# A change to a kernel

A Trainium2 kernel in raw Bass. Each change is traced through the code before it is run; then its result is given, and at the end why.

## The inputs

From the reference program:

~~~python
D_MODEL = 1024
BATCH = 1
SEQ = 256
DEPTH = 1
DEC_BATCH = 8
DEC_SEQ = 8
PAST_LEN = 2048
PAGE_SIZE = 128
N_META = 16
HEAD_DIM = 64
A_WIDTH = D_MODEL // 2
A_HEADS = A_WIDTH // HEAD_DIM
B_WIDTH = D_MODEL // 2
B_HEADS = B_WIDTH // HEAD_DIM
W_LORA = 64
A_LORA = 64
G_LORA = 128
A_PROJ = 3 * A_WIDTH + W_LORA + A_LORA + G_LORA
B_PROJ = 3 * B_WIDTH + B_HEADS
P_TOTAL = A_PROJ + B_PROJ + 2 * D_MODEL
N_GROUPS = 4
EXP_PER_GROUP = 8
N_EXPERTS = N_GROUPS * EXP_PER_GROUP
TOP_K_IN_GROUP = 2
EXPERT_FF = D_MODEL // 4
Q_BLOCK = 128
RMS_EPS = 1e-6
GN_EPS = 64e-5
NEG_INF = -1e30
kernel_name = 'rwkv7_fox_gated_hier_moe_step'
~~~

The reference program's inputs, by name, type and shape:

~~~text
x_prompt: float32 [1, 256, 1024]
x_sample: float32 [8, 8, 1024]
cache_k: float32 [1, 160, 128, 8, 64]
cache_v: float32 [1, 160, 128, 8, 64]
cache_logf: float32 [1, 160, 128, 8]
state_rwkv: float32 [1, 8, 8, 64, 64]
state_shift: float32 [1, 8, 1792]
page_table: int32 [8, 16]
meta_tokens: float32 [16, 1024]
ln1_w: float32 [1, 1024]
w_in: float32 [1, 1024, 5384]
rwkv_mu: float32 [1, 1792]
rwkv_w0: float32 [1, 512]
rwkv_w2: float32 [1, 64, 512]
rwkv_a0: float32 [1, 512]
rwkv_a2: float32 [1, 64, 512]
rwkv_g2: float32 [1, 128, 512]
rwkv_k_k: float32 [1, 512]
rwkv_k_a: float32 [1, 512]
rwkv_r_k: float32 [1, 8, 64]
rwkv_lnx_w: float32 [1, 512]
rwkv_lnx_b: float32 [1, 512]
fox_q_norm: float32 [1, 64]
fox_k_norm: float32 [1, 64]
fox_f_bias: float32 [1, 8]
proj_a: float32 [1, 512, 1024]
proj_b: float32 [1, 512, 1024]
w_out: float32 [1, 1024, 1024]
ln2_w: float32 [1, 1024]
router_grp: float32 [1, 1024, 4]
router_exp: float32 [1, 1024, 32]
exp_w1: float32 [1, 32, 1024, 256]
exp_w3: float32 [1, 32, 1024, 256]
exp_w2: float32 [1, 32, 256, 1024]
ln_f: float32 [1024]
~~~

## The kernel

This version passes the check below. Parts that the changes do not touch are left out, as marked.

~~~python
import math
import concourse.bass as bass
from concourse import mybir
from contextlib import ExitStack
DM, SEQ, NMETA, HD = 1024, 256, 16, 64
DB, DS = 8, 8
PAGE, NPAGES = 128, 16
AW = BW = DM // 2
NH = AW // HD
NPAIR = NH // 2
LORA, GL = 64, 128
AP_ = 3 * AW + 2 * LORA + GL
NG, EPG, FF = 4, 8, 256
NE = NG * EPG
LP = NMETA + SEQ
NS = DB * DS
T = LP + NS
P = 128
KT = DM // P
ROWS = [P, P, T - 2 * P]
NT = len(ROWS)
ATILES = AP_ // P
ZC = 1 + LP + DB * (1 + DS)
TW = NT * P
CH = 32
LAST = LP % CH
NCH = LP // CH + 1
DECAY = math.exp(-0.5)
RMS_EPS, GN_EPS, NEG = 1e-6, 64e-5, -1e30
SLOTS, SLOT = 8, 2048
# ... lines 31 to 37 left out
class Chain:
    def __init__(self, eng, sem):
        self.eng, self.sem, self.n, self.at = eng, sem, 0, 0
    def __call__(self, ins):
        ins.then_inc(self.sem, 1)
        self.n += 1
        self.eng.wait_ge(self.sem, self.at + self.n)
# ... lines 45 to 47 left out
class Space:
    def __init__(self, tensor, lo, hi):
        self.t, self.at, self.hi = tensor, lo, hi
    def __call__(self, *shape, parts=P):
        n = math.prod(shape)
        assert self.at + n <= self.hi, (self.at, n, self.hi)
        v = self.t[0:parts, self.at:self.at + n]
        self.at += n
        if len(shape) > 1:
            names = [f"d{i}" for i in range(len(shape))]
            v = v.rearrange(f"p ({' '.join(names)}) -> p {' '.join(names)}",
                            **{a: s for a, s in zip(names[1:], shape[1:])})
        return v
def bc(ap, axis, n):
    shape = list(ap.shape)
    return ap.unsqueeze(axis).broadcast_to(shape[:axis] + [n] + shape[axis:])
def build(nc, A, O):
    f32, i32 = mybir.dt.float32, mybir.dt.int32
    ALU, ACT, AX = mybir.AluOpType, mybir.ActivationFunctionType, mybir.AxisListType
    add, sub, mult, vmax, vmin = ALU.add, ALU.subtract, ALU.mult, ALU.max, ALU.min
    ctx = ExitStack()
    sems = {}
    def S(name):
        if name not in sems:
            sems[name] = nc.alloc_semaphore(name=name)
        return sems[name]
# ... lines 74 to 77 left out
    with ctx:
        NF = 53000
        arena = ctx.enter_context(nc.sbuf_tensor("arena", [P, NF], f32))
        pt_row = ctx.enter_context(nc.sbuf_tensor("pt_row", [1, DB * NPAGES], i32))
        pt_col = ctx.enter_context(nc.sbuf_tensor("pt_col", [P, 1], i32))
        bank = [ctx.enter_context(nc.psum_tensor(f"bank{i}", [P, 512], f32)) for i in range(8)]
        slot = [arena[:, i * SLOT:(i + 1) * SLOT] for i in range(SLOTS)]
        full = [S(f"slot_full{i}") for i in range(SLOTS + 7)]
        keep = Space(arena, SLOTS * SLOT, NF)
        ident = keep(P)
# ... lines 88 to 94 stand in the diff
        half_bc = keep(P)
        small = keep(256)
        mark_x = keep.at
        xnT = keep(KT, T)
        obT = keep(NPAIR, T)
        q_all = keep(DB, NPAIR, 2 * DS)
        knT = keep(NPAIR, NS)
        newmask = keep(DB, NH, DS, parts=DS)
        base = keep.at
        tail = NF - 4 * SLOT
        wslot = slot + [arena[:, base + i * SLOT:base + (i + 1) * SLOT] for i in range(3)]
        wslot += [arena[:, tail + i * SLOT:tail + (i + 1) * SLOT] for i in range(4)]
        assert 3 * SLOT <= ATILES * ZC + NPAIR * T
        ln_row = A["ln_rows"]
        sp1 = Space(arena, base, NF)
        za = sp1(ATILES, ZC)
        zb = sp1(NT, 3 * BW)
        qkT = sp1(2 * NPAIR, T)
        lf = sp1(NT, NH)
        causal01 = sp1(NT, LP)
        addmask = sp1(NT, LP)
        selneg = sp1(NH, P, parts=NH)
        cT = sp1(LP, parts=NH)
        mark1 = sp1.at
        xt = sp1(NT, DM)
        mark_xn = sp1.at
        xn = sp1(NT, DM)
        lnb = sp1(DM)
        prm_rows = sp1(P)
        qkn = sp1(2, HD)
        fb = sp1(NH)
        wf = sp1(KT, NH)
        shift_tm = sp1(AP_, parts=DB)
        cn_tm = sp1(NH)
        cn8 = sp1(DB, NH, parts=DS)
        shift_out = sp1(AP_, parts=1 + DB)
        lft = sp1(4, NT, NH)
        junk = xn
        ss, ms, rt, rstd = (small[:, i * NT:(i + 1) * NT] for i in range(4))
        s16 = [sp1(NT, 2 * NH) for _ in range(4)]
        sq = xt
        spf = Space(arena, mark_xn, mark_xn + NT * DM)
# ... lines 137 to 140 left out
        rep16 = spf(P, parts=NMETA)
        fnm, fsum, frs = (spf(2, 2) for _ in range(3))
        mnm, msum, mrs = (spf(1) for _ in range(3))
        UNITS = [(g, e) for g in range(NPAIR) for e in range(2)]
# ... lines 145 to 151 stand in the diff
            return [sp.value_load(pt_row[0:1, bass.ds(b * NPAGES + 4 * (s % 4) + n, 1)], min_val=0,
                                  max_val=A["ck"].shape[0] - 1) for n in range(4)]
        def load_pages(sp, s, pages):
            src = A["ck"] if s < 4 else A["cv"]
            for n in range(4):
                sp.dma_start(slot[s][:, n * BW:(n + 1) * BW],
                             src[bass.ds(pages[n], 1)].rearrange("a p n -> (a p) n")).then_inc(full[s], 16)
        gates_dram = nc.dram_tensor("gates_dram", (2 * (DM // P), P, T), f32, kind="Internal").ap()
        NGT = 2 * (DM // P)
        GT_PRE, GT_PAIRS = 10, 12
        stage = [arena[:, NF - (2 - i) * T:NF - (1 - i) * T] for i in range(2)]
        def merge_load(n):
            return A["w_proj"][n] if n < 4 else A["w_out"][n - 4]
        def gate_mm(pe, j, b, ks):
            n, a = divmod(j, 2)
            if a == 0 and ks[0] == 0:
                pe.wait_ge(full[n], first_fill[n])
            w = slot[n].rearrange("p (k a n) -> p k a n", k=KT, a=2)
            for k in ks:
                mm = nc.tensor.matmul(bank[b][:, 0:T], w[:, k, a, :], xnT[:, k, :], start=(k == 0), stop=(k == KT - 1))
            return mm
# ... lines 173 to 178 left out
        with nc.Block("proj") as block:
# ... lines 180 to 202 left out
            def _(pool):
                ch = Chain(pool, S("pool_self"))
                def mask(ap, pattern, op, fill, basev, cmul):
                    ch(nc.gpsimd.affine_select(out=ap, in_=ap, compare_op=op, fill=fill, base=basev,
                                               pattern=pattern, channel_multiplier=cmul))
                ch(nc.gpsimd.memset(ident, 0.0))
                mask(ident, [[-1, P]], ALU.not_equal, 1.0, 0, 1)
                ch(nc.gpsimd.memset(ones, 1.0))
                pool.sem_inc(S("ident_ready"), 1)
                ch(nc.gpsimd.memset(za[:, :, 0:1], 0.0))
                ch(nc.gpsimd.memset(selneg, 0.0))
                mask(selneg, [[-1, NH], [0, P]], ALU.not_equal, -1.0, 0, 1)
                for m, fill0 in ((causal01, 1.0), (addmask, 0.0)):
# ... lines 216 to 222 stand in the diff
                        mask(v, [[-w, P // w], [0, w]], ALU.is_ge, 0.0, 0, 1)
                        mask(v, [[w, P // w], [0, w]], ALU.is_ge, 0.0, w - 1, -1)
                    ch(nc.gpsimd.memset(m[0:LAST, 2, 0:LAST], 1.0))
# ... lines 226 to 232 stand in the diff
                mask(cmg, [[DS, P // DS]], ALU.is_ge, 0.0, DS - 1, -1)
# ... lines 234 to 240 stand in the diff
                        ch(nc.gpsimd.tensor_copy(cm4[r], cmg[r, 2 * i + 2:2 * i + 6]))
                ch(nc.gpsimd.memset(tri_tok, 1.0))
                mask(tri_tok, [[1, P]], ALU.is_gt, 0.0, 0, -1)
                ch(nc.gpsimd.memset(headones, 0.0))
                ch(nc.gpsimd.memset(headones[0:HD, 0:HD], 1.0))
                ch(nc.gpsimd.memset(headones[HD:P, HD:P], 1.0))
                ch(nc.gpsimd.memset(half_bc, 0.0))
                for i in range(4):
                    mask(half_bc.rearrange("p (e d) -> p e d", e=2), [[-16, 2], [0, HD]], ALU.not_equal, 1.0, -32 * i, 1)
                ch(nc.gpsimd.memset(newmask, 0.0))
                mask(newmask, [[0, DB], [0, NH], [1, DS]], ALU.is_ge, NEG, 0, -1)
# ... lines 252 to 256 left out
                mask(selm.rearrange("h (a q) -> h a q", q=NMETA), [[-1, NH], [0, NMETA]], ALU.not_equal, -1.0, 0, 1)
                ch(nc.gpsimd.tensor_copy(rep16.rearrange("p (a q) -> p a q", q=NMETA),
                                         bc(ident[0:NMETA, 0:NMETA], 1, NH)))
                pool.wait_ge(S("lf_ready"), 1)
                out = S("out_done")
                for dst, dst_s, src in ((O["lf_p"], O["lf_s"], lf),):
                    nc.gpsimd.dma_start(dst[0:P, :], src[:, 0, :]).then_inc(out, 16)
                    nc.gpsimd.dma_start(dst[P:2 * P, :], src[:, 1, :]).then_inc(out, 16)
                    nc.gpsimd.dma_start(dst[2 * P:LP, :], src[0:NMETA, 2, :]).then_inc(out, 16)
                    nc.gpsimd.dma_start(dst_s, src[NMETA:ROWS[2], 2, :]).then_inc(out, 16)
# ... lines 267 to 271 left out
                ch(nc.gpsimd.tensor_tensor(newmask, newmask, bc(cn8, 3, DS), sub))
                pool.wait_ge(S("qk_ready"), 1)
                for (dst, dst_s), col in (((O["k_p"], O["k_s"]), BW), ((O["v_p"], O["v_s"]), 2 * BW)):
                    c = slice(col, col + BW)
# ... lines 276 to 280 left out
                for e in range(2):
                    r = slice(e * HD, (e + 1) * HD)
# ... lines 283 to 363 left out
            def _(pe):
# ... lines 365 to 486 left out
                for j in range(ATILES):
                    cols = za[:, j, LP:ZC:1 + DS]
# ... lines 489 to 501 left out
            def _(dve):
# ... lines 503 to 540 left out
                nc.vector.tensor_scalar(s16[1], s16[0], 1.0 / HD, RMS_EPS, mult, add).then_inc(S("qk_ms"), 1)
# ... lines 542 to 593 left out
                nc.vector.tensor_reduce(mnm, bank[2][:, 0:LP], AX.X, vmax, negate=True).then_inc(S("mnm_ready"), 1)
# ... lines 595 to 599 left out
                for e in range(2):
                    src = qkT[e * HD:(e + 1) * HD, 0:4, LP:T].rearrange("p g (b t) -> p b g t", b=DB)
# ... lines 602 to 613 left out
        low = Space(arena, base, base + ATILES * ZC)
        gate = sp3(NPAIR, T)
        bonus = sp3(NPAIR, T)
        ar = sp3(5, NPAIR, TW)
        pend = sp3(NPAIR, NCH + DB)
# ... lines 619 to 630 left out
        AL, BE, KA_, RH, VV = range(5)
# ... lines 632 to 637 left out
        with nc.Block("rwkv_pre") as block:
            @block.sync
            def _(sp):
                sp.dma_start(lora, A["lora"]).then_inc(S("lora_in"), 16)
                for j in range(GT_PRE):
                    sp.wait_ge(S("gt_sb"), j + 1)
                    sp.dma_start(gates_dram[j], stage[j % 2]).then_inc(S(f"gt_out{j % 2}"), 16)
# ... lines 645 to 647 left out
                for i in range(2):
                    sp.wait_ge(S(f"gt_out{i}"), 16 * (GT_PRE // 2))
# ... lines 650 to 669 left out
            def _(pe):
                def gate_tile(j):
                    if j >= 2:
                        pe.wait_ge(S("gt_sb"), j - 1)
                    gate_mm(pe, j, 6 + j % 2, range(KT)).then_inc(S("gt_ps"), 1)
# ... lines 675 to 715 left out
            def _(act):
                def gate_out(j):
# ... lines 718 to 720 left out
                    nc.scalar.activation(stage[j % 2], bank[6 + j % 2][:, 0:T], ACT.Copy).then_inc(S("gt_sb"), 1)
# ... lines 722 to 755 left out
                for j in range(5, GT_PRE):
                    gate_out(j)
            @block.vector
            def _(dve):
# ... lines 760 to 781 left out
                for g in range(NPAIR):
                    ch(shifted(g, ar[:, RH, g, 0:T]))
# ... lines 784 to 801 left out
                for g in range(NPAIR):
                    ch(nc.vector.scalar_tensor_tensor(out=pex[:, g, :], in0=ar[:, RH, g, 0:T],
# ... lines 804 to 812 left out
                for g in range(NPAIR):
                    dve.wait_ge(S("bon_ps"), g + 1)
                    ch(nc.vector.tensor_tensor(bonus[:, g, :], bank[(5, 0, 1, 2)[g]][:, 0:T], ar[:, VV, g, 0:T], mult))
                dve.wait_ge(S("pin_ready"), 1)
                ch(nc.vector.tensor_tensor(arT(BE), av, pin, mult))
                ch(nc.vector.tensor_tensor(arT(KA_), kraw, pin, mult))
                dve.wait_ge(S("pex_ready"), 1)
                ch(nc.vector.tensor_tensor(arT(AL), kkr, pex, mult))
                dve.wait_ge(S("p_ready"), 1)
                ch(nc.vector.tensor_tensor(arT(RH), arT(RH), cs, mult))
                ch(nc.vector.tensor_copy(pend[:, :, 0:NCH - 1], cs[:, :, CH - 1:LP:CH]))
                ch(nc.vector.tensor_copy(pend[:, :, NCH - 1:NCH], cs[:, :, LP - 1:LP]))
                ch(nc.vector.tensor_copy(pend[:, :, NCH:], cs[:, :, LP + DS - 1:T:DS]))
        retire()
        assert low.at == base
# ... lines 828 to 834 stand in the diff
        v_tm, be_tm, ke_tm = (sp4(NPAIR, NT, P) for _ in range(3))
        mark_qb = sp4.at
# ... lines 837 to 855 stand in the diff
            return slice(j * P + CH * i, j * P + CH * i + CH)
        def chunk(c):
            return c // 4, (strips[c % 4] if c < NCH - 1 else slice(0, LAST)), slice(CH * c, min(CH * c + CH, LP))
        SLOTS_OF = ((0, 2, 0), (0, 4, 2), (2, 4, 6))
        assert LP - 2 * P == LAST and NCH == 9
        with nc.Block("rwkv_pairs") as block:
            @block.sync
            def _(sp):
                for g in range(NPAIR):
                    for b in range(DB):
                        sp.dma_start(stin[hs[b % 2], g, b // 2, :].rearrange("p (h k) -> p h k", h=2),
                                     A["state"][b, 2 * g:2 * g + 2].rearrange("h v k -> v h k"))\
                            .then_inc(S(f"w_state{g}"), 16)
                for g in range(NPAIR):
                    sp.wait_ge(S("w_so_sb"), g + 1)
                    for b in range(DB):
                        sp.dma_start(O["rw_s"][b, 2 * g:2 * g + 2].rearrange("h v k -> v h k"),
                                     sout[hs[b % 2], g, b // 2, :].rearrange("p (h k) -> p h k", h=2))\
                            .then_inc(S("w_out"), 16)
                for n, j in enumerate(range(GT_PRE, GT_PAIRS)):
                    sp.wait_ge(S("w_gt_sb"), n + 1)
                    sp.dma_start(gates_dram[j], stage[1]).then_inc(S("w_gt_out"), 16)
                load_pages(sp, GT_PRE // 2, page_numbers(sp, GT_PRE // 2, 0))
                sp.wait_ge(S("w_gt_out"), 16 * (GT_PAIRS - GT_PRE))
                sp.wait_ge(S("w_sp_sb"), 1)
                for g in range(NPAIR):
                    sp.dma_start(O["rw_p"][2 * g:2 * g + 2].rearrange("h v k -> v h k"),
                                 soutp[hs[g % 2], g // 2, :].rearrange("p (h k) -> p h k", h=2)).then_inc(S("w_out"), 16)
                sp.wait_ge(S("w_out"), 16 * (NPAIR * DB + NPAIR))
            @block.gpsimd
            def _(pool):
                ch = Chain(pool, S("w_pool"))
                ch(nc.gpsimd.memset(scaled, 0.0))
                ch(nc.gpsimd.memset(sbd, 0.0))
                for g in range(NPAIR):
                    if g >= 2:
                        pool.wait_ge(S("w_bkT"), g - 1)
                    for n, src in enumerate((BE, KA_)):
                        for lo, hi, w, p0, p1 in ((0, LP - LAST, CH, 0, NCH - 1), (LP - LAST, LP, LAST, NCH - 1, NCH),
                                                  (LP, T, DS, NCH, NCH + DB)):
                            v = lambda a: a[:, lo:hi].rearrange("p (c t) -> p c t", t=w)
                            ch(nc.gpsimd.tensor_tensor(v(scaled[:, g % 2, n, :]), v(ar[:, src, g, :]),
                                                       bc(pend[:, g, p0:p1], 2, w), mult))
                    pool.sem_inc(S("w_bk"), 1)
                for g in range(NPAIR):
                    pool.wait_ge(S("w_x_sb"), g + 1)
                    ch(nc.gpsimd.tensor_copy(xl[0:LAST, g, :], um[0:LAST, g, 2, :]))
                pool.sem_inc(S("w_xl"), 1)
                for g in range(NPAIR):
                    if g >= 2:
                        pool.wait_ge(S("w_sn_ps"), g - 1)
                    ch(nc.gpsimd.tensor_tensor(vmm[:, g % 2], bc(v_tm[:, g, 2, :], 1, 4), bc(cm4, 2, P), mult))
                    pool.sem_inc(S("w_vmm"), 1)
            @block.tensor
            def _(pe):
                mm_ = nc.tensor.matmul
                def turn(b, src, name):
                    for j in range(NT):
                        mm = nc.tensor.transpose(bank[b][:, j * P:(j + 1) * P], src[:, j * P:(j + 1) * P], ident)
                    mm.then_inc(S(name), 1)
                def prepare(g):
                    if g:
                        pe.wait_ge(S("w_al_sb"), g)
                    turn(0, ar[:, AL, g, :], "w_alT")
                    if g:
                        pe.wait_ge(S("w_v_sb"), g)
                    turn(1, ar[:, VV, g, :], "w_vT")
# ... lines 923 to 935 stand in the diff
                    if g:
                        pe.wait_ge(S("w_bk_sb"), 2 * g)
                    turn(6, scaled[:, g % 2, 0, :], "w_beT")
                    turn(7, scaled[:, g % 2, 1, :], "w_bkT")
                def blocks(out, lhs, rhs):
                    for j in range(NT):
                        for h in range(2):
                            for i in range(4):
                                mm = mm_(out(h, j, i), lhs(h, j, i), rhs(h, j, i), start=True, stop=True)
                    return mm
                N_ = lambda g: lambda h, j, i: nn[strips[i], g, h, j, :]
                Q_ = lambda g, lo, hi: lambda h, j, i: qb[strips[i], g, h, j, lo:hi, :].rearrange("p a c -> p (a c)")
                x_at = lambda b, at: lambda h, j, i: bank[b][strips[i], at + (h * NT + j) * CH:at + (h * NT + j + 1) * CH]
                y_at = lambda b, w: lambda h, j, i: bank[b][strips[i], (h * NT + j) * 2 * CH:(h * NT + j) * 2 * CH + w * CH]
                tm_at = lambda b: lambda h, j, i: bank[b][strips[i], j * P + h * HD:j * P + h * HD + HD]
                tm = lambda m, g: lambda h, j, i: m[strips[i], g, j, hs[h]]
                def level(g, n):
                    bx, by = 2 * g, 2 * g + 1
                    if n == 1:
# ... lines 955 to 957 left out
                            pe.wait_ge(S("w_v_sb"), NPAIR)
                        if g == 1:
                            pe.wait_ge(S("w_mk"), NPAIR - 1)
                        if g == 2:
# ... lines 962 to 980 stand in the diff
                for n in range(1, 6):
                    for g in range(NPAIR):
                        level(g, n)
                for g in range(NPAIR):
                    pe.wait_ge(S(f"w_state{g}"), 16 * DB)
                    for q in range(4):
                        mm = nc.tensor.transpose(bank[2 * g][:, q * P:(q + 1) * P], stin[:, g, q, :], ident)
# ... lines 988 to 994 stand in the diff
                                mm = mm_(bank[i][hs[h], g * 96 + j * CH:g * 96 + (j + 1) * CH], al_tm[strips[i], g, j, hs[h]],
                                         qb[strips[i], g, h, j, 0, :], start=True, stop=True)
                mm.then_inc(S("w_wt"), 1)
                pe.wait_ge(S("w_s0_sb"), NPAIR)
                for g in range(NPAIR):
                    blocks(tm_at(4 + g), Q_(g, 0, 1), tm(bvn, g)).then_inc(S("w_x"), 1)
                def sample_u(g):
# ... lines 1002 to 1026 stand in the diff
                                         src[strips[i], g, 2, hs[h]], val[strips[i], lo:hi, hs[h]], start=first, stop=not first)
                    mm.then_inc(S("w_sn_ps"), 1)
                def sample_out(g):
                    pe.wait_ge(S("w_snew"), g + 1)
                    if g:
# ... lines 1032 to 1044 stand in the diff
                    j, r, cols = chunk(c)
# ... lines 1046 to 1063 stand in the diff
                    if c < 8:
                        n, q = divmod(c, 4)
                        mm = gate_mm(pe, GT_PRE + n, 2 + n, range(2 * q, 2 * q + 2))
                        if q == 3:
                            mm.then_inc(S("w_gt"), 1)
                pe.wait_ge(S("w_s"), NCH)
                pe.wait_ge(S("w_gt_sb"), GT_PAIRS - GT_PRE)
                for g in range(NPAIR):
                    for j in range(NT):
                        for h in range(2):
                            for i in range(4):
                                mm_(bank[i][hs[h], g * 96 + j * CH:g * 96 + (j + 1) * CH], v_tm[strips[i], g, j, hs[h]],
                                    cd[strips[i], g, h, 1, j, :], start=True, stop=False)
                            for i in range(4):
# ... lines 1078 to 1088 stand in the diff
                cp = lambda out, in_, **k: nc.scalar.activation(out, in_, ACT.Copy, **k)
                b3 = lambda b: bank[b][:, 0:NT * P].rearrange("p (j t) -> p j t", j=NT)
                for g in range(NPAIR):
                    act.wait_ge(S("w_alT"), g + 1)
                    cp(al_tm[:, g], b3(0), scale=-1.0).then_inc(S("w_al_sb"), 1)
                    act.wait_ge(S("w_vT"), g + 1)
                    cp(v_tm[:, g], b3(1)).then_inc(S("w_v_sb"), 1)
                    act.wait_ge(S("w_beT"), g + 1)
# ... lines 1097 to 1112 stand in the diff
                wv = wt.rearrange("p g j (i c) -> p (g j) i c", i=4)
                act.wait_ge(S("w_wt"), 1)
                for i in (2, 3):
                    cp(wv[:, :, i, :], bank[i][:, 0:384].rearrange("p (a c) -> p a c", c=CH)).then_inc(S("w_wt_sb"), 1)
                for g in range(NPAIR):
                    act.wait_ge(S("w_x"), g + 1)
                    cp(um[:, g], b3(4 + g)).then_inc(S("w_x_sb"), 1)
                for g in range(NPAIR):
                    act.wait_ge(S("w_os"), g + 1)
                    cp(ar[:, AL, g, LP:T], bank[5][:, 0:NS]).then_inc(S("w_os_sb"), 1)
                    act.wait_ge(S("w_so"), g + 1)
                    cp(sout[:, g].rearrange("p q t -> p (q t)"), bank[6][:, :]).then_inc(S("w_so_sb"), 1)
                for n in range(GT_PAIRS - GT_PRE):
                    act.wait_ge(S("w_gt"), n + 1)
                    if n:
                        act.wait_ge(S("w_gt_out"), 16 * n)
                    cp(stage[1], bank[2 + n][:, 0:T]).then_inc(S("w_gt_sb"), 1)
                act.wait_ge(S("w_or"), NCH)
                for g in range(NPAIR):
                    cp(ar[:, AL, g, 0:LP], bank[4 + g][:, P:P + LP]).then_inc(S("w_o1_sb"), 1)
                act.wait_ge(S("w_sp_ps"), 1)
                cp(soutp.rearrange("p q t -> p (q t)"), bank[4][:, 0:2 * P]).then_inc(S("w_sp_sb"), 1)
            @block.vector
            def _(dve):
                ch = Chain(dve, S("w_dve"))
                TT, STT = nc.vector.tensor_tensor, nc.vector.scalar_tensor_tensor
                for g in range(NPAIR):
                    dve.wait_ge(S("w_pr"), g + 1)
                    for h in range(2):
                        b = bank[2 + 2 * (g % 2) + h]
# ... lines 1143 to 1168 stand in the diff
                    nc.vector.tensor_copy(wv[:, :, i, :], bank[i][:, 0:384].rearrange("p (a c) -> p a c", c=CH))\
# ... lines 1170 to 1197 stand in the diff
                    x = um[r, :, j, :] if c < NCH - 1 else xl[r]
# ... lines 1199 to 1211 stand in the diff
                ov = ar[:, AL].rearrange("p g (j i c) -> p (g j) i c", i=4, c=CH)
                for i in range(4):
                    ch(TT(ov[:, :, i, :], ov[:, :, i, :], bank[i][:, 0:384].rearrange("p (a c) -> p a c", c=CH), add))
        retire()
        low = Space(arena, base, base + ATILES * ZC)
        oo = low(NPAIR, T)
        osq = low(NPAIR, T)
        oT = lambda g: ar[:, AL, g, 0:T]
        sp5 = Space(arena, base + ATILES * ZC + NPAIR * T, NF)
        kT = [sp5(2 * NH, NPAGES * 32) for _ in range(2)]
        mark_const = sp5.at
# ... lines 1223 to 1226 left out
        qs = Space(arena, base, base + ATILES * ZC)(DB, 2 * NH, 32)
        mark_pp = sp5.at
        pp = sp5(NPAGES, PAGE)
        pT = sp5(NPAGES, NH * DS)
        pre = Space(arena, mark_pp, sp5.at)
# ... lines 1232 to 1241 left out
        after = sp5(P)
        assert mark3 <= mark_const
        ovs = Space(arena, mark3, NF)(T)
        NPOST = NGT - GT_PAIRS
        with nc.Block("rwkv_post") as block:
            @block.sync
            def _(sp):
                for n in range(NPOST):
                    j = GT_PAIRS + n
                    sp.wait_ge(S("p_gt_sb"), n + 1)
                    sp.dma_start(gates_dram[j], stage[j % 2]).then_inc(S(f"p_gt_out{j % 2}"), 16)
# ... lines 1253 to 1257 left out
            def _(pool):
# ... lines 1259 to 1265 left out
                ch(nc.gpsimd.affine_select(out=tri_key, in_=tri_key, compare_op=ALU.is_gt, fill=0.0, base=0,
# ... lines 1267 to 1271 left out
                ch(nc.gpsimd.tensor_tensor(hs8, ident[:, 0:NH], ident[:, 32:32 + NH], add))
                for i in (2, 3):
                    ch(nc.gpsimd.tensor_tensor(hs8, hs8, ident[:, 32 * i:32 * i + NH], add))
                ch(nc.gpsimd.tensor_copy(hsel[:, :, 0:2 * DS].rearrange("p g (e q) -> p g e q", e=2),
                                         bc(hs8.rearrange("p (g e) -> p g e", e=2), 3, DS)))
                pool.wait_ge(S("lfg_in"), 16)
            @block.tensor
            def _(pe):
# ... lines 1280 to 1282 left out
                def gate_tile(j):
# ... lines 1284 to 1286 left out
                    gate_mm(pe, j, 6 + j % 2, range(KT)).then_inc(S("p_gt"), 1)
# ... lines 1288 to 1300 left out
            def _(act):
                def gate_out(j):
# ... lines 1303 to 1306 left out
                    nc.scalar.activation(stage[j % 2], bank[6 + j % 2][:, 0:T], ACT.Copy).then_inc(S("p_gt_sb"), 1)
# ... lines 1308 to 1316 left out
            def _(dve):
                ch = Chain(dve, S("post_dve"))
                for g in range(NPAIR):
                    dve.wait_ge(S("om_ps"), g + 1)
                    nc.vector.scalar_tensor_tensor(out=oo[:, g, :], in0=bank[g][:, 0:T], scalar=-1.0 / HD, in1=oT(g),
# ... lines 1322 to 1324 left out
                nc.vector.tensor_scalar(ovs, bank[4][:, 0:T], 1.0 / HD, GN_EPS, mult, add).then_inc(S("ov_ready"), 1)
# ... lines 1326 to 1341 left out
        def page_load(eng, dst, src, page, sem):
            eng.dma_start(dst, src[bass.ds(page, 1)].rearrange("a p n -> (a p) n")).then_inc(sem, 16)
# ... lines 1344 to 1347 left out
        with nc.Block("cache") as block:
# ... lines 1349 to 1476 left out
            def _(act):
# ... lines 1478 to 1491 left out
                for b in range(DB):
# ... lines 1493 to 1495 left out
                    for i in range(5):
                        src, dst = ((bank[i][:, :].rearrange("p (n k) -> p n k", k=32), pp[:, :, 32 * i:32 * i + 32])
# ... lines 1498 to 1507 left out
            def _(dve):
# ... lines 1509 to 1515 left out
                def turn_bias(b):
                    src = bass.AP(rsuf.tensor, rsuf.offset + b * NPAGES * NH, [rsuf.ap[0], [NH, NPAGES], [1, 32]])
# ... lines 1518 to 1582 left out
        with nc.Block("merge") as block:
# ... lines 1584 to 1594 left out
            def _(pe):
                for d in range(ND):
                    b0 = 2 * (d % 4)
# ... lines 1598 to 1636 left out
            def _(dve):
                for d in range(ND):
                    b0 = 2 * (d % 4)
# ... lines 1640 to 1676 left out
        with nc.Block("route") as block:
# ... lines 1678 to 1744 left out
            def _(dve):
                ch = Chain(dve, S("route_dve"))
                TT, TS, STT, TR = (nc.vector.tensor_tensor, nc.vector.tensor_scalar, nc.vector.scalar_tensor_tensor,
# ... lines 1748 to 1771 left out
                def first(x, m, d, w, oh):
# ... lines 1773 to 1851 left out
        with nc.Block("moe") as block:
# ... lines 1853 to 1989 left out
            def _(act):
                def halves(src, dst, wait, done, v):
                    for half in range(2):
                        act.wait_ge(S(wait), v + half + 1)
                        nc.scalar.activation(dst(half), bank[src + half][:, :], ACT.Copy).then_inc(S(done), 1)
# ... lines 1995 to 2136 left out
def kernel(**inputs):
# ... lines 2138 to 2180 left out
    for n, a in arrays.items():
        a = _np.ascontiguousarray(a)
        maps["in_" + n] = a
        A[n] = nc.dram_tensor("in_" + n, a.shape, _mybir.dt.from_np(a.dtype), kind="ExternalInput").ap()
    for n, s in outs.items():
        O[n] = nc.dram_tensor("out_" + n, s, _mybir.dt.float32, kind="ExternalOutput").ap()
    A["cn_dram"] = nc.dram_tensor("cn_dram", (NS, NH), _mybir.dt.float32, kind="Internal").ap()
# ... lines 2188 to 2196 left out
~~~

## The check

Each version is built for the chip and then run in the instruction-level simulator with its race detector on. The run must end, and the outputs must be finite and agree with the reference within bounds. A version can fail by a data race, a semaphore race, a deadlock, NaN or inf, wrong values, a read of memory that it has not written, or a refusal by the build. The simulator fills memory that was never written with NaN and refuses most reads of bytes that still belong to an earlier tile.

## Change 1, to the kernel above

~~~diff
--- before.py
+++ after.py
@@ -88,7 +88,7 @@
         ones = keep(P)
         headones = keep(P)
         tri_tok = keep(P)
-        n_st, n_ts, m_si = (keep(NT, CH) for _ in range(3))
+        n_st, m_si = (keep(NT, CH) for _ in range(2))
         cm4 = keep(4)
         ident32 = keep(CH)
         prm = keep(NPRM)
@@ -145,7 +145,7 @@
         NU = len(UNITS)
         vcol = lambda h: slice(2 * BW + h * HD, 2 * BW + (h + 1) * HD)
         PW = [P, P, NMETA]
-        f_st, f_ts, f_si = (sp1(NT, P) for _ in range(3))
+        f_st, f_si = (sp1(NT, P) for _ in range(2))
         cmg = sp1(P // DS)
         A_vs = O["v_s"].rearrange("(b t) n -> b t n", t=DS)
         def page_numbers(sp, s, b):
@@ -216,7 +216,7 @@
                     ch(nc.gpsimd.memset(m, fill0))
                 mask(causal01, [[-P, NT], [1, LP]], ALU.is_ge, 0.0, 0, -1)
                 mask(addmask, [[P, NT], [-1, LP]], ALU.is_ge, NEG, 0, 1)
-                for m in (f_st, f_ts, f_si):
+                for m in (f_st, f_si):
                     ch(nc.gpsimd.memset(m, 1.0))
                     for j, w in ((0, CH), (1, CH), (2, DS)):
                         v = m[:, j, :].rearrange("p (c w) -> p c w", w=w)
@@ -226,7 +226,6 @@
                     v = m[:, 2, T - 2 * P:P]
                     ch(nc.gpsimd.memset(v, 0.0))
                 mask(f_st, [[0, NT], [1, P]], ALU.is_gt, 0.0, 0, -1)
-                mask(f_ts, [[0, NT], [-1, P]], ALU.is_gt, 0.0, 0, 1)
                 mask(f_si, [[0, NT], [1, P]], ALU.is_ge, 0.0, 0, -1)
                 ch(nc.gpsimd.memset(cmg, 1.0))
                 mask(cmg, [[-DS, P // DS]], ALU.is_ge, 0.0, 0, 1)
@@ -234,7 +233,7 @@
                 ch(nc.gpsimd.memset(cm4, 0.0))
                 for i in range(4):
                     r = slice(CH * i, CH * i + CH)
-                    for m, f, sign in ((n_st, f_st, -1.0), (n_ts, f_ts, -1.0), (m_si, f_si, 1.0)):
+                    for m, f, sign in ((n_st, f_st, -1.0), (m_si, f_si, 1.0)):
                         ch(nc.gpsimd.tensor_scalar(m[r], f[r, :, r], sign, None, mult))
                     ch(nc.gpsimd.tensor_copy(ident32[r], ident[r, r]))
                     if i < 3:
@@ -828,7 +827,7 @@
         stin = low(NPAIR, 4, P)
         sout = stin
         s0c = low(NPAIR, DB, HD)
-        sbd = low(NPAIR, P)
+        sbd = low(NPAIR, HD)
         sp4 = Space(arena, mark3, NF)
         al_tm = sp4(NPAIR, NT, P)
         wt = al_tm
@@ -837,19 +836,19 @@
         qb = sp4(NPAIR, 2, NT, 3, CH)
         mark_nn = sp4.at
         nn = sp4(NPAIR, 2, NT, CH)
-        snew = Space(arena, mark_nn, sp4.at)(DB, HD)
         cd = sp4(NPAIR, 2, 2, NT, CH)
         mark_bv = sp4.at
         bvn = sp4(NPAIR, NT, P)
         scaled = Space(arena, mark_bv, sp4.at)(2, 2, TW)
         sv = Space(arena, mark_bv, sp4.at)
-        us = sv(4, P)
+        us_a = sv(4, P)
         vmm = sv(2, 4, P)
         um = sp4(NPAIR, NT, P)
         xl = sp4(NPAIR, P)
         fin = Space(arena, mark_qb, mark_nn)
-        snp = fin(NPAIR, HD)
         soutp = fin(2, P)
+        us = [us_a, fin(4, P)]
+        snew = [Space(arena, mark_nn, mark_nn + DB * HD)(DB, HD), fin(DB, HD)]
         hs = [slice(h * HD, (h + 1) * HD) for h in range(2)]
         strips = [slice(CH * i, CH * i + CH) for i in range(4)]
         def tok(j, i):
@@ -923,13 +922,12 @@
                     if g >= 2:
                         pe.wait_ge(S("w_mk"), g - 1)
                     b0 = 2 + 2 * (g % 2)
-                    for src, rhs, at, w in ((BE, slice(AL, RH + 1, RH - AL), 0, 2), (KA_, slice(AL, RH + 1, RH - AL), 192, 2),
-                                            (AL, slice(BE, BE + 1), 384, 1)):
+                    for src, at in ((BE, 0), (KA_, 192)):
                         for j in range(NT):
                             for i in range(4):
                                 for h in range(2):
-                                    mm = mm_(bank[b0 + h][strips[i], at + j * w * CH:at + (j + 1) * w * CH],
-                                             ar[hs[h], src, g, tok(j, i)], ar[hs[h], rhs, g, tok(j, i)],
+                                    mm = mm_(bank[b0 + h][strips[i], at + 2 * j * CH:at + 2 * (j + 1) * CH],
+                                             ar[hs[h], src, g, tok(j, i)], ar[hs[h], AL:RH + 1:RH - AL, g, tok(j, i)],
                                              start=True, stop=True)
                     mm.then_inc(S("w_pr"), 1)
                     pe.wait_ge(S("w_bk"), g + 1)
@@ -962,19 +960,15 @@
                             pe.wait_ge(S("w_mk"), NPAIR)
                         if g == 3:
                             pe.wait_ge(S("w_bk_sb"), 2 * NPAIR)
-                        blocks(x_at(bx, 0), Q_(g, 1, 2), N_(g))
-                        blocks(x_at(bx, 192), N_(g), Q_(g, 1, 2)).then_inc(S("w_lx"), 1)
-                        blocks(tm_at(by), Q_(g, 2, 3), tm(v_tm, g)).then_inc(S("w_ly"), 1)
+                        blocks(x_at(bx, 0), N_(g), Q_(g, 1, 2)).then_inc(S("w_lx"), 1)
+                        blocks(tm_at(by), Q_(g, 2, 3), tm(v_tm, g)).then_inc(S("w_bv"), 1)
                         return
+                    pe.wait_ge(S("w_t_sb"), NPAIR * (n - 2) + g + 1)
+                    if n < 5:
+                        pe.wait_ge(S("w_q_sb"), NPAIR * (n - 2) + g + 1)
                     if n == 2:
-                        pe.wait_ge(S("w_l1_sb"), g + 1)
                         pe.wait_ge(S("w_bv_sb"), g + 1)
-                    else:
-                        pe.wait_ge(S("w_lx_sb"), NPAIR * (n - 3) + g + 1)
-                        pe.wait_ge(S("w_ly_sb"), NPAIR * (n - 3) + g + 1)
-                    if n < 5:
-                        blocks(x_at(bx, 0), Q_(g, 1, 2), N_(g)).then_inc(S("w_lx"), 1)
-                    w = 2 if n < 4 else 1
+                    w = 2 if n < 5 else 1
                     blocks(y_at(by, w), N_(g), Q_(g, 0, w)).then_inc(S("w_ly"), 1)
                 for g in range(NPAIR):
                     prepare(g)
@@ -988,7 +982,7 @@
                     mm.then_inc(S("w_s0T"), 1)
                 pe.wait_ge(S("w_s0_sb"), 2)
                 for g in range(NPAIR):
-                    pe.wait_ge(S("w_ly_sb"), 3 * NPAIR + max(g, 1) + 1)
+                    pe.wait_ge(S("w_t_sb"), 4 * NPAIR + max(g, 1) + 1)
                     for j in range(NT):
                         for h in range(2):
                             for i in range(4):
@@ -1002,25 +996,24 @@
                     if g == 0:
                         pe.wait_ge(S("w_wt_sb"), 4)
                         pe.wait_ge(S("w_x_sb"), NPAIR)
-                    else:
-                        pe.wait_ge(S("w_us"), g)
-                        pe.wait_ge(S("w_os_sb"), g)
                     for i in range(3):
                         for h in range(2):
                             mm = mm_(bank[h][strips[i], 0:4 * HD], wt[hs[h], g, 2, strips[i]],
                                      s0c[hs[h], g, 2 * i:2 * i + 4, :].rearrange("p b v -> p (b v)"), start=True, stop=True)
                     mm.then_inc(S("w_su"), 1)
+                def sample_old(g):
+                    if g:
+                        pe.wait_ge(S("w_os_sb"), g)
                     for b in range(DB):
                         for h in range(2):
                             mm = mm_(bank[5][hs[h], b * DS:(b + 1) * DS], s0c[hs[h], g, b, :],
                                      ar[hs[h], RH, g, LP + b * DS:LP + (b + 1) * DS], start=True, stop=True)
                     mm.then_inc(S("w_os"), 1)
                 def sample_state(g):
-                    pe.wait_ge(S("w_us"), g + 1)
                     pe.wait_ge(S("w_vmm"), g + 1)
                     if g:
                         pe.wait_ge(S("w_snew"), g)
-                    for src, val, first in ((ke_tm, vmm[:, g % 2], True), (be_tm, us, False)):
+                    for src, val, first in ((ke_tm, vmm[:, g % 2], True), (be_tm, us[g % 2], False)):
                         for h in range(2):
                             for i, (lo, hi, _) in enumerate(SLOTS_OF):
                                 mm = mm_(bank[2 + i][hs[h], 0:(hi - lo) * HD].rearrange("p (s v) -> p s v", v=HD),
@@ -1032,13 +1025,20 @@
                         pe.wait_ge(S("w_so_sb"), g)
                     for q in range(4):
                         mm = nc.tensor.transpose(bank[6][:, q * P:(q + 1) * P],
-                                                 snew[:, 2 * q:2 * q + 2, :].rearrange("p b v -> p (b v)"), ident)
+                                                 snew[g % 2][:, 2 * q:2 * q + 2, :].rearrange("p b v -> p (b v)"), ident)
                     mm.then_inc(S("w_so"), 1)
-                for g in range(NPAIR):
-                    sample_u(g)
+                sample_u(0)
+                sample_old(0)
+                for g in range(NPAIR):
+                    pe.wait_ge(S("w_us"), g + 1)
+                    if g < NPAIR - 1:
+                        sample_u(g + 1)
                     sample_state(g)
-                    sample_out(g)
-                pe.wait_ge(S("w_zero"), 1)
+                    if g < NPAIR - 1:
+                        sample_old(g + 1)
+                    if g:
+                        sample_out(g - 1)
+                sample_out(NPAIR - 1)
                 pe.wait_ge(S("w_os_sb"), NPAIR)
                 pe.wait_ge(S("w_so_sb"), NPAIR)
                 for c in range(NCH):
@@ -1046,18 +1046,21 @@
                     if c:
                         pe.wait_ge(S("w_s"), c)
                     for g in range(NPAIR):
-                        mm = mm_(bank[1][r, g * P:(g + 1) * P], wt[:, g, j, r], sbd[:, g, :], start=True, stop=True)
+                        for h in range(2):
+                            mm = mm_(bank[1][r, g * P + h * HD:g * P + h * HD + HD], wt[hs[h], g, j, r], sbd[hs[h], g, :],
+                                     start=True, stop=True)
                     mm.then_inc(S("w_u"), 1)
                     for g in range(NPAIR):
-                        mm = mm_(bank[4 + g][:, P + cols.start:P + cols.stop], sbd[:, g, :], ar[:, RH, g, cols],
-                                 start=True, stop=True)
+                        for h in range(2):
+                            mm = mm_(bank[4 + g][hs[h], P + cols.start:P + cols.stop], sbd[hs[h], g, :],
+                                     ar[hs[h], RH, g, cols], start=True, stop=True)
                     mm.then_inc(S("w_or"), 1)
                     for src, val, first in ((ke_tm, v_tm, True), (be_tm, um, False)):
                         if not first:
                             pe.wait_ge(S("w_um"), c + 1)
                         for g in range(NPAIR):
                             for h in range(2):
-                                mm = mm_(bank[0][hs[h], g * P + h * HD:g * P + h * HD + HD], src[r, g, j, hs[h]],
+                                mm = mm_(bank[0][hs[h], g * HD:(g + 1) * HD], src[r, g, j, hs[h]],
                                          val[r, g, j, hs[h]], start=first and g == 0,
                                          stop=not first and g == NPAIR - 1)
                     mm.then_inc(S("w_sp"), 1)
@@ -1078,11 +1081,10 @@
                                 mm = mm_(bank[i][hs[h], g * 96 + j * CH:g * 96 + (j + 1) * CH], um[strips[i], g, j, hs[h]],
                                          cd[strips[i], g, h, 0, j, :], start=False, stop=True)
                 mm.then_inc(S("w_o"), 1)
-                pe.wait_ge(S("w_snp"), 1)
                 pe.wait_ge(S("w_o1_sb"), 1)
                 for q in range(2):
                     mm = nc.tensor.transpose(bank[4][:, q * P:(q + 1) * P],
-                                             snp[:, 2 * q:2 * q + 2, :].rearrange("p g v -> p (g v)"), ident)
+                                             sbd[:, 2 * q:2 * q + 2, :].rearrange("p g v -> p (g v)"), ident)
                 mm.then_inc(S("w_sp_ps"), 1)
             @block.scalar
             def _(act):
@@ -1097,16 +1099,19 @@
                     cp(be_tm[:, g], b3(6)).then_inc(S("w_bk_sb"), 1)
                     act.wait_ge(S("w_bkT"), g + 1)
                     cp(ke_tm[:, g], b3(7)).then_inc(S("w_bk_sb"), 1)
-                for g in range(NPAIR):
-                    act.wait_ge(S("w_ly"), g + 1)
+                qv = lambda g: qb[:, g].rearrange("p h j a c -> p (h j) a c")[:, :, 1, :]
+                for g in range(NPAIR):
+                    act.wait_ge(S("w_lx"), g + 1)
+                    cp(qv(g), bank[2 * g][:, 0:192].rearrange("p (a c) -> p a c", c=CH)).then_inc(S("w_q_sb"), 1)
+                    act.wait_ge(S("w_bv"), g + 1)
                     if g == 0:
                         act.wait_ge(S("w_bkT"), NPAIR)
                     cp(bvn[:, g], b3(2 * g + 1)).then_inc(S("w_bv_sb"), 1)
-                for n in (2, 3, 4):
+                for n in (2, 3):
                     for g in range(NPAIR):
-                        act.wait_ge(S("w_lx"), NPAIR * (n - 1) + g + 1)
-                        act.wait_ge(S("w_ly"), NPAIR * (n - 1) + g + 1)
-                        cp(nn[:, g].rearrange("p h j c -> p (h j c)"), bank[2 * g][:, 0:192]).then_inc(S("w_lx_sb"), 1)
+                        act.wait_ge(S("w_ly"), NPAIR * (n - 2) + g + 1)
+                        cp(qv(g), bank[2 * g + 1][:, 0:384].rearrange("p (a s c) -> p a s c", s=2, c=CH)[:, :, 1, :])\
+                            .then_inc(S("w_q_sb"), 1)
                 for g in range(NPAIR):
                     act.wait_ge(S("w_s0T"), g + 1)
                     cp(s0c[:, g].rearrange("p b v -> p (b v)"), bank[2 * g][:, :]).then_inc(S("w_s0_sb"), 1)
@@ -1143,26 +1148,25 @@
                         v = b[:, 0:384].rearrange("p (s j w c) -> p w j s c", s=2, j=NT, w=2)
                         ch(TT(qb[:, g, h, :, 1:3, :], v[:, 0], bc(n_st, 2, 2), mult))
                         ch(TT(cd[:, g, h].rearrange("p s j c -> p j s c"), v[:, 1], bc(m_si, 2, 2), mult))
-                        ch(TT(nn[:, g, h], b[:, 384:480].rearrange("p (j c) -> p j c", c=CH), n_ts, mult))
                     q = qb[:, g].rearrange("p h j a c -> p (h j) a c")
+                    nv = nn[:, g].rearrange("p h j c -> p (h j) c")
+                    ch(nc.vector.transpose(nv, q[:, :, 1, :]))
                     ch(TT(q[:, :, 0, :], q[:, :, 1, :], bc(ident32, 1, 2 * NT), add))
                     dve.sem_inc(S("w_mk"), 1)
                 for n in range(1, 6):
                     for g in range(NPAIR):
                         q = qb[:, g].rearrange("p h j a c -> p (h j) a c")
-                        k = NPAIR * (n - 1) + g + 1
+                        nv = nn[:, g].rearrange("p h j c -> p (h j) c")
                         if n == 1:
-                            dve.wait_ge(S("w_lx"), k)
-                            x = bank[2 * g][:, 0:384].rearrange("p (s a c) -> p s a c", s=2, c=CH)
-                            nc.vector.tensor_copy(nn[:, g].rearrange("p h j c -> p (h j) c"), x[:, 0])
-                            nc.vector.tensor_copy(q[:, :, 1, :], x[:, 1]).then_inc(S("w_l1_sb"), 1)
+                            dve.wait_ge(S("w_lx"), g + 1)
+                            nc.vector.transpose(nv, bank[2 * g][:, 0:192].rearrange("p (a c) -> p a c", c=CH))\
+                                .then_inc(S("w_t_sb"), 1)
                             continue
-                        dve.wait_ge(S("w_ly"), k)
+                        dve.wait_ge(S("w_ly"), NPAIR * (n - 2) + g + 1)
                         y = bank[2 * g + 1][:, 0:384].rearrange("p (a s c) -> p a s c", s=2, c=CH)
-                        if n < 4:
-                            dve.wait_ge(S("w_lx"), k)
-                            nc.vector.tensor_copy(q[:, :, 1, :], y[:, :, 1, :])
-                        TT(q[:, :, 0, :], q[:, :, 0, :], y[:, :, 0, :], add).then_inc(S("w_ly_sb"), 1)
+                        if n < 5:
+                            nc.vector.transpose(nv, y[:, :, 1, :])
+                        TT(q[:, :, 0, :], q[:, :, 0, :], y[:, :, 0, :], add).then_inc(S("w_t_sb"), 1)
                 wv = wt.rearrange("p g j (i c) -> p (g j) i c", i=4)
                 dve.wait_ge(S("w_wt"), 1)
                 for i in (0, 1):
@@ -1170,28 +1174,29 @@
                         .then_inc(S("w_wt_sb"), 1)
                 A3 = slice(0, 3 * CH)
                 dve.wait_ge(S("w_xl"), 1)
-                for g in range(NPAIR):
-                    dve.wait_ge(S("w_su"), g + 1)
-                    if g:
-                        dve.wait_ge(S("w_sn_ps"), g)
-                    for h in range(2):
-                        ch(TT(us[A3, :, hs[h]], bank[h][A3, 0:4 * HD].rearrange("p (s v) -> p s v", v=HD),
-                              bc(um[A3, g, 2, hs[h]], 1, 4), add))
-                    ch(TT(us[A3], us[A3], bc(cm4[A3], 2, P), mult))
-                    dve.sem_inc(S("w_us"), 1)
-                    ch(nc.vector.tensor_reduce(um[A3, g, 2, :], us[A3].rearrange("p s v -> p v s"), AX.X, add))
-                    if g:
-                        dve.wait_ge(S("w_so"), g)
-                    else:
-                        dve.wait_ge(S("w_lx"), 4 * NPAIR)
-                    ch(TT(snew, s0c[:, g], bc(pend[:, g, NCH:], 2, HD), mult))
+                def add_old(g):
                     dve.wait_ge(S("w_sn_ps"), g + 1)
                     for i, (lo, hi, b) in enumerate(SLOTS_OF):
-                        v = snew[:, b:b + hi - lo, :]
+                        v = snew[g % 2][:, b:b + hi - lo, :]
                         ch(TT(v, v, bank[2 + i][:, 0:(hi - lo) * HD].rearrange("p (s v) -> p s v", v=HD), add))
                     dve.sem_inc(S("w_snew"), 1)
-                ch(nc.vector.memset(bank[0][:, :], 0.0))
-                dve.sem_inc(S("w_zero"), 1)
+                for g in range(NPAIR):
+                    u = us[g % 2]
+                    dve.wait_ge(S("w_su"), g + 1)
+                    for h in range(2):
+                        ch(TT(u[A3, :, hs[h]], bank[h][A3, 0:4 * HD].rearrange("p (s v) -> p s v", v=HD),
+                              bc(um[A3, g, 2, hs[h]], 1, 4), add))
+                    ch(TT(u[A3], u[A3], bc(cm4[A3], 2, P), mult))
+                    dve.sem_inc(S("w_us"), 1)
+                    if g:
+                        add_old(g - 1)
+                    ch(nc.vector.tensor_reduce(um[A3, g, 2, :], u[A3].rearrange("p s v -> p v s"), AX.X, add))
+                    if g >= 2:
+                        dve.wait_ge(S("w_so"), g - 1)
+                    elif g == 0:
+                        dve.wait_ge(S("w_ly"), 4 * NPAIR)
+                    ch(TT(snew[g % 2], s0c[:, g], bc(pend[:, g, NCH:], 2, HD), mult))
+                add_old(NPAIR - 1)
                 for c in range(NCH):
                     j, r, cols = chunk(c)
                     dve.wait_ge(S("w_u"), c + 1)
@@ -1199,13 +1204,10 @@
                     TT(um[r, :, j, :], bank[1][r, :].rearrange("p (g v) -> p g v", g=NPAIR), x, add)\
                         .then_inc(S("w_um"), 1)
                     dve.wait_ge(S("w_or"), c + 1)
-                    ch(TT(sbd, sbd, bc(pend[:, :, c], 2, P), mult))
+                    ch(TT(sbd, sbd, bc(pend[:, :, c], 2, HD), mult))
                     dve.wait_ge(S("w_sp"), c + 1)
-                    TT(sbd, sbd, bank[0][:, :].rearrange("p (g v) -> p g v", g=NPAIR), add).then_inc(S("w_s"), 1)
-                dve.wait_ge(S("w_s"), NCH)
-                for h in range(2):
-                    ch(nc.vector.tensor_copy(snp[hs[h]], sbd[hs[h], :, hs[h]]))
-                dve.sem_inc(S("w_snp"), 1)
+                    TT(sbd, sbd, bank[0][:, 0:NPAIR * HD].rearrange("p (g v) -> p g v", g=NPAIR), add)\
+                        .then_inc(S("w_s"), 1)
                 dve.wait_ge(S("w_o"), 1)
                 dve.wait_ge(S("w_o1_sb"), NPAIR)
                 dve.wait_ge(S("w_os_sb"), NPAIR)
~~~

### Trace

1. The diff, hunk by hunk.
   - Masks: `n_ts` and `f_ts` go, with their memsets, `affine_select` and per-strip scale.
   - `sbd` shrinks from (NPAIR, P) to (NPAIR, HD).
   - `us` and `snew` become two-deep lists. `snp` goes.
   - `prepare`: the third product (AL against BE, columns 384 to 480) goes.
   - `level`: one product each on `w_lx`, `w_bv` and `w_ly`, with waits on `w_t_sb` and `w_q_sb`.
   - `w_wt` loop: the wait changes to `w_t_sb`.
   - `sample_u` is split, `sample_old` is new, and the group loop is pipelined.
   - Chunk loop: per-head products for banks 1, 4+g and 0. The `w_zero` and `w_snp` waits go.
   - ACT: `qv` copies on `w_q_sb`.
   - DVE: `nc.vector.transpose` into `nn`, `add_old`, narrower `sbd`, and no bank 0 memset.

2. Masks. Both `n_ts` and `f_ts` lose writer and reader together: the only reader of `n_ts` printed is the `TT(nn..., n_ts, mult)` line, which is removed. The next mask on Pool, `f_si`, still follows a completed `ch`. Closed.

3. New overlays. `fin` runs from `mark_qb` to `mark_nn`, 4·2·3·3·32 = 2304 elements. `soutp` 256 + `us[1]` 512 + `snew[1]` 512 = 1280, which fits. `snew[0]` takes 512 of `nn`'s 768. Can `us[1]` be written while PE still reads `qb`? DVE writes it after `w_su` reaches 2, and PE issues that after the `Q_(g, 0, 1)` products of `w_x`. The Trainium skill (TensorE page) says matmuls complete in program order, so those reads have ended. `snew[0]` waits `w_ly` at 4·NPAIR = 16, and the increments are n = 2..5 times 4 groups = 16. Closed.

4. `prepare`. `AL:RH + 1:RH - AL` is 0:4:3, planes 0 and 3, the same two planes as before. `at` 0 and 192, width 64, three j: columns 0 to 384. DVE reads only 0:384. `nn` is now written by `nc.vector.transpose(nv, q[:, :, 1, :])`, six 32-wide blocks per partition strip, after the chained write of `qb` planes 1:3. `w_mk` follows it. Closed.

5. Level counters. `w_t_sb`: n=1 gives 4, n=2..5 give 16, total 20. PE at n=2, g=0 waits 1; at n=3, g=0 waits 5; at n=5, g=3 waits 16. `w_q_sb`: 4 at n=1 and 8 at n=2,3, total 12; PE at n=4, g=3 waits 12. The `w_wt` wait for g=3 is 16+3+1 = 20, met. Is bank 2g+1 rewritten too early? At n=3, PE has waited for DVE (`w_t_sb`) and for ACT (`w_q_sb`). At n=5 the n=4 reader is DVE alone. Closed for writes.

6. Same bank, two readers: at n=1 ACT's `cp(qv(g), bank[2 * g]...)` and DVE's transpose of `bank[2 * g]` both follow `w_lx` with nothing between them. At n=2 and 3 both read `bank[2 * g + 1]` after `w_ly`. The Trainium skill (PSUM page) says that ScalarE and VectorE reading one bank and quadrant together do collide, reads against reads included. Neither access writes these bytes, so whether the simulator's detector objects is not shown. This stays open as a possible failure dependent on timing.

7. Bank 0 without the memset. `start=first and g == 0` is issued per h; each h covers its own two quadrants, and by the skill's zero region it clears the bank's bits there. Later groups then overwrite at their columns and the second source adds. DVE reads 0:256, all written. The missing `w_zero` is harmless.

8. Pipelined sample loop, DVE against PE. DVE g=1 needs `w_su` 2, posted by PE in trip 0. `add_old(0)` needs `w_sn_ps` 1, also trip 0. DVE g=2 needs `w_so` 1 from `sample_out(0)` in PE trip 1. `us[0]` is rewritten at g=2 only after `w_sn_ps` 1. That pair alone does not lock.

9. The same loop, PE against ACT. ACT's printed and unchanged order per g is: wait `w_os` g+1, copy bank 5, inc `w_os_sb`; wait `w_so` g+1, copy bank 6, inc `w_so_sb`. PE's order is `sample_old(g + 1)` before `sample_out(g - 1)`. By trips:
   - Before the loop: `sample_old(0)` has no wait and brings `w_os` to 1. ACT copies, `w_os_sb` = 1, then waits for `w_so` 1.
   - Trip 0: `sample_u(1)`, `sample_state(0)`, then `sample_old(1)` waits `w_os_sb` 1, met; `w_os` = 2. There is no `sample_out`.
   - Trip 1: `w_us` 2 is met, `sample_u(2)`, `sample_state(1)` waits `w_snew` 1, met by `add_old(0)`. Then `sample_old(2)` waits `w_os_sb` 2.

10. Can `w_os_sb` reach 2? Its second increment is ACT's g=1 copy, behind `act.wait_ge(S("w_so"), 1)`. The first `w_so` increment is in `sample_out(0)`, which stands after `sample_old(2)` in the same PE trip. PE waits for ACT and ACT waits for PE, both in program order. No other printed line increments `w_so` or `w_os_sb`. In the old order `sample_out(0)` came before the next group's bank 5 products, so the cycle is new.

11. Weighing. The cycle of step 10 is independent of timing: `w_os_sb` stays at 1, `w_so` at 0, and DVE then stalls behind PE. The read-read overlap in step 6 comes earlier in execution but is only possible, and it involves no write. The forecast is a deadlock in the pairs block, at PE's wait in `sample_old(2)`.

Verdict before the run: it deadlocks (chance of passing: 3 in 100).

### Result

The version failed with a data race.

~~~text
PsumBankConflict: PSUM bank conflict (core 0): DVE READ(bank0) and the earlier Activation READ(bank0) both use PSUM bank 0, partitions 0-31, and nothing orders them: the earlier instruction is Activation instruction #127 and engine DVE is only synchronized with Activation instructions through #124.
Prior Instruction I-3910 : ACT Activation wait:S[w_lx]>=1 out=[dt.float32@arena_set+44304:[[53000, 128], [96, 6], [1, 32]]] in=[dt.float32@bank0_set:[[512, 128], [1, 192]], 0, 1, 0] func=ActivationFunctionType.Copy  update:S[w_q_sb]++1
Current Instruction I-4048 : DVE StreamTranspose wait:S[w_lx]>=1 out=[dt.float32@arena_set+46576:[[53000, 128], [1, 192]]] in=[dt.float32@bank0_set:[[512, 128], [1, 192]]]  update:S[w_t_sb]++1
~~~

## Trying a fix

Step 6 found it: `I-3910` (ACT, posting `w_q_sb`) and `I-4048` (DVE, posting `w_t_sb`) both read bank 0 after `w_lx`, unordered. DVE must wait for `w_q_sb` at n=1, and at n=2 and 3 too. Step 10's deadlock needs `sample_out(g - 1)` moved before `sample_old(g + 1)`.

~~~diff
--- before.py
+++ after.py
@@ -1035,8 +1035,8 @@
                         sample_u(g + 1)
                     sample_state(g)
+                    if g:
+                        sample_out(g - 1)
                     if g < NPAIR - 1:
                         sample_old(g + 1)
-                    if g:
-                        sample_out(g - 1)
                 sample_out(NPAIR - 1)
                 pe.wait_ge(S("w_os_sb"), NPAIR)
@@ -1160,8 +1160,11 @@
                         if n == 1:
                             dve.wait_ge(S("w_lx"), g + 1)
+                            dve.wait_ge(S("w_q_sb"), g + 1)
                             nc.vector.transpose(nv, bank[2 * g][:, 0:192].rearrange("p (a c) -> p a c", c=CH))\
                                 .then_inc(S("w_t_sb"), 1)
                             continue
                         dve.wait_ge(S("w_ly"), NPAIR * (n - 2) + g + 1)
+                        if n < 4:
+                            dve.wait_ge(S("w_q_sb"), NPAIR * (n - 1) + g + 1)
                         y = bank[2 * g + 1][:, 0:384].rearrange("p (a s c) -> p a s c", s=2, c=CH)
                         if n < 5:
~~~

ACT posts `w_q_sb` 4 times per level for n=1 to 3, so DVE's targets run 1 to 12 and follow ACT's read of the same bank. ACT waits there only on PE, and PE's products at a level wait only for posts from before that level, so no cycle arises. With the swap, `w_so` 1 precedes the wait for `w_os_sb` 2. The remaining risk is the chunk loop: its per-head products write one quadrant of bank 1 from two row tiles, which the check may refuse. A pass is likelier than not. Chance of passing: 72 in 100.

The patched version failed with a data race.

~~~text
PsumBankConflict: PSUM bank conflict (core 0): PE WRITE(bank1) and the earlier PE WRITE(bank1) both use PSUM bank 1, partitions 0-31, and nothing orders them: the earlier instruction is PE instruction #1683 and engine PE is only synchronized with PE instructions through #1682. PSUM collision: two Tensor Engine matmuls from different row tiles (stationary operands at SBUF partitions 0 and 64, tiling mode 64x32) write the same PSUM bank quadrant (partitions 0-31 and 0-31) without ordering. The PE array runs different row tiles of one tiling mode concurrently; on trn2 this is NRT error 1004 (PSUM_COLLISION) at 4 or more fp32 columns per matmul and silently wrong sums at 1-2 columns. Order the two with a semaphore wait, or put them on different banks. (neuron-cc's scheduler fences such pairs, in a pass concourse does not run; Tile serializes the accesses to each PSUM bank.)
[cut]
~~~

### A second try, on top of the first

The first try's fault is gone: the message names no ACT or DVE read, and the run gets to the chunk loop. A fault that it hid now shows. The change split each 128-row product into two per-head products on `bank[1][r, ...]`. With `hs[h]` the stationary operands start at partitions 0 and 64, while `r` at c=0 is partitions 0-31 for both. PE instructions #1682 and #1683 thus come from different row tiles, and queue order does not order their writes. `bank[4 + g]` escapes, since its output quadrants follow `hs[h]`; bank 0 keeps one row tile per chunk, and `w_s` separates chunks. A completion wait is needed between the heads. Issuing all h=0 products first needs one per chunk; moving a head elsewhere would need another bank. `w_u` can carry it: PE waits for 2c+1, DVE for 2c+2.

~~~diff
--- before.py
+++ after.py
@@ -1046,9 +1046,11 @@
                     if c:
                         pe.wait_ge(S("w_s"), c)
-                    for g in range(NPAIR):
-                        for h in range(2):
+                    for h in range(2):
+                        if h:
+                            pe.wait_ge(S("w_u"), 2 * c + 1)
+                        for g in range(NPAIR):
                             mm = mm_(bank[1][r, g * P + h * HD:g * P + h * HD + HD], wt[hs[h], g, j, r], sbd[hs[h], g, :],
                                      start=True, stop=True)
-                    mm.then_inc(S("w_u"), 1)
+                        mm.then_inc(S("w_u"), 1)
                     for g in range(NPAIR):
                         for h in range(2):
@@ -1203,5 +1205,5 @@
                 for c in range(NCH):
                     j, r, cols = chunk(c)
-                    dve.wait_ge(S("w_u"), c + 1)
+                    dve.wait_ge(S("w_u"), 2 * (c + 1))
                     x = um[r, :, j, :] if c < NCH - 1 else xl[r]
                     TT(um[r, :, j, :], bank[1][r, :].rearrange("p (g v) -> p g v", g=NPAIR), x, add)\
~~~

Each chunk posts `w_u` twice, so the nine chunks post 18 and DVE's last target is 18. PE's wait for 2c+1 is met by its own earlier h=0 product, so it cannot lock. The next chunk's first increment follows `w_s`, which DVE posts after its `w_u` wait, so counts do not mix. A left-out user of `w_u`, or a later hidden fault in the narrowed state's outputs, is the remaining risk. Chance of passing: 85 in 100.

The patched version passed the check.

The run confirms the three orders together; the `sample_out` swap was not tested alone, and the patched version was not run on a chip. The second try misreads "only synchronized with PE instructions through #1682": the pair's earlier write is #1683, and #1682 is only the last one ordered. The cure gives up the overlap of both engines' reads at n = 1 to 3, and of the two heads' products on bank 1.

## Why change 1 failed

The Trainium skill's PSUM page forbids two engines one bank and quadrant together, reads included; on a chip colliding reads mostly return wrong data. Before the change ACT and DVE read different banks at each level.

The page also forbids TensorE writes from different row tiles into one bank and quadrant together. One full-height product per group, against a block-diagonal `sbd`, kept the chunk loop clear of that.

The trace in hindsight. Step 6 found the exact pair and then set it aside with "Neither access writes these bytes, so whether the simulator's detector objects is not shown". The page that the step cited includes reads. Step 6's "a possible failure dependent on timing" and step 11's "only possible" were therefore wrong: two waits on the same `w_lx` value leave the pair unordered on every schedule. It also executes long before the sample loop, so it is met first, and the forecast of a deadlock named the wrong failure.

The cycle in steps 9 and 10 stands in the printed code, though no run showed it. The patched version no longer has it: PE issues `sample_out(g - 1)` before `sample_old(g + 1)`.

The trace never tested bank 1 in the chunk loop. Step 1 listed its per-head products, and step 7 examined bank 0 alone. The run after the first try showed that conflict; the patched version puts a wait on `w_u` between the heads.

To carry over. When a change lets two engines access one PSUM bank and quadrant, check that some wait orders the two accesses, since even two reads collide there. When a matmul is split by contraction half into different row tiles of one tiling mode, check that the halves write different banks or quadrants, or that a completion wait or an explicit drain stands between them.
